# A change to a kernel

A Trainium2 kernel in raw Bass for eight cores. Each change is traced through the code before it is run; then its result is given, and at the end why.

## The inputs

From the reference program:

~~~python
D_MODEL = 1024
BATCH = 32
SEQ = 2048
DEPTH = 1
N_HEADS = 16
N_KV_HEADS = 4
HEAD_DIM = 64
D_ATTN = N_HEADS * HEAD_DIM
D_KV = N_KV_HEADS * HEAD_DIM
WINDOW = 128
BLOCK = 128
KSPAN = BLOCK + 2 * WINDOW
NEG_INF = -1e30
D_CONV = D_MODEL
CONV_WIDTH = 3
N_EXPERTS = 16
CAPACITY_FACTOR = 2
D_FF_EXPERT = 2048
DEEPNORM_ALPHA = (2.0 * DEPTH) ** 0.25
DEEPNORM_BETA = (8.0 * DEPTH) ** -0.25
LN_EPS = 1e-5
IN_SPLITS = (D_ATTN, D_KV, D_KV, D_CONV, D_CONV, D_CONV, D_MODEL, D_MODEL)
D_IN = sum(IN_SPLITS)
SPLIT_IDX = [int(c) for c in np.cumsum(IN_SPLITS)[:-1]]
def setup_inputs(seed: int = 0) -> dict:
    key = jax.random.key(seed)
    ks = jax.random.split(key, 18)
    f32 = jnp.float32
    nrm = lambda k, s: jax.random.normal(k, s, f32)
    L = DEPTH
    col_scale = np.ones((D_IN,), np.float32)
    col_scale[D_ATTN + D_KV:D_ATTN + 2 * D_KV] = DEEPNORM_BETA
    w_in = nrm(ks[3], (L, D_MODEL, D_IN)) * (D_MODEL ** -0.5) * jnp.asarray(col_scale)
    return {
        "x": nrm(ks[0], (BATCH, SEQ, D_MODEL)),
        "ln0_g": 1.0 + 0.02 * nrm(ks[1], (D_MODEL,)),
        "ln0_b": 0.02 * nrm(ks[2], (D_MODEL,)),
        "w_in": w_in,
        "conv_w": nrm(ks[4], (L, CONV_WIDTH, D_CONV)) * (CONV_WIDTH ** -0.5),
        "attn_sink": 0.5 * nrm(ks[5], (L, N_HEADS)),
        "w_attn_o": nrm(ks[6], (L, D_ATTN, D_MODEL)) * (D_ATTN ** -0.5) * DEEPNORM_BETA,
        "w_conv_o": nrm(ks[7], (L, D_CONV, D_MODEL)) * (D_CONV ** -0.5) * DEEPNORM_BETA,
        "w_out": nrm(ks[8], (L, D_MODEL, D_MODEL)) * (D_MODEL ** -0.5) * DEEPNORM_BETA,
        "ln1_g": 1.0 + 0.02 * nrm(ks[9], (L, D_MODEL)),
        "ln1_b": 0.02 * nrm(ks[10], (L, D_MODEL)),
        "w_router": nrm(ks[11], (L, D_MODEL, N_EXPERTS)) * (D_MODEL ** -0.5),
        "w_gate": nrm(ks[12], (L, N_EXPERTS, D_MODEL, D_FF_EXPERT)) * (D_MODEL ** -0.5),
        "w_up": nrm(ks[13], (L, N_EXPERTS, D_MODEL, D_FF_EXPERT)) * (D_MODEL ** -0.5),
        "w_down": nrm(ks[14], (L, N_EXPERTS, D_FF_EXPERT, D_MODEL)) * (D_FF_EXPERT ** -0.5) * DEEPNORM_BETA,
        "ln2_g": 1.0 + 0.02 * nrm(ks[15], (L, D_MODEL)),
        "ln2_b": 0.02 * nrm(ks[16], (L, D_MODEL)),
    }
~~~

## The kernel

This version passes the check below. Parts that the changes do not touch are left out, as marked.

~~~python
import numpy as np
import concourse.bass as bass
import concourse.mybir as mybir
from contextlib import ExitStack
from concourse.bass_utils import run_bass_kernel_spmd
F32 = mybir.dt.float32
BF16 = mybir.dt.bfloat16
I32 = mybir.dt.int32
U32 = mybir.dt.uint32
AF = mybir.ActivationFunctionType
ALU = mybir.AluOpType
D = 1024
SEQ = 2048
NT16 = SEQ // 128
NEXP = 16
CAP = 256
DFF = 2048
ALPHA = 2.0 ** 0.25
EPS = 1e-5
NCORES = 8
WBIG_COLS = 9728
OQ, OKV, OCONV, OE1, OE2, OWO = 0, 1024, 1536, 4608, 6656, 8704
NFS = 7
PPS = 27
def key_blocks(n):
    return [kb for kb in (n - 1, n, n + 1) if 0 <= kb < NT16]
class Program:
    def __init__(self, nseq):
        self.nseq = nseq
        self.steps = []
        self.seen = {}
        self.ordinal = {}
        self.held = {}
        self.bank_of = {}
        self.former = {}
        self.turn = {}
    def take(self, use, bank):
        self.bank_of[use] = bank
        self.former[use] = self.held.get(bank)
        self.held[bank] = use
    def next_bank(self, ring):
        i = self.turn.get(ring, 0)
        self.turn[ring] = i + 1
        return ring[i % len(ring)]
    def put(self, *st):
        k = st[0]
        self.seen[k] = self.seen.get(k, 0) + 1
        self.ordinal[st] = self.seen[k]
        self.steps.append(st)
        if k in ("q", "k", "v"):
            self.take(st + (0,), self.next_bank((0, 1, 2, 3)))
        elif k == "cv":
            self.take(st + (0,), st[4] if st[4] < 2 else 2 + (st[2] * 4 + st[3]) % 2)
        elif k == "p3":
            self.take(st + (0,), st[5])
        elif k == "qk":
            for kbi in range(len(key_blocks(st[2]))):
                self.take(st + (kbi,), self.next_bank((4, 5, 6)))
        elif k in ("pv", "otr", "xtr", "rt"):
            self.take(st + (0,), 7)
        elif k == "wo":
            self.take(st + (0,), 4)
            self.take(st + (1,), 5)
        elif k == "x1t":
            self.take(st + (0,), 6)
    def at(self, *st):
        return self.ordinal[st]
def spread(P, main, side):
    done = 0
    for i, st in enumerate(main):
        P.put(*st)
        upto = (i + 1) * len(side) // len(main)
        while done < upto:
            for x in side[done]:
                P.put(*x)
            done += 1
def order_of_work(nseq):
    P = Program(nseq)
    NJ = 2 * nseq
    def norm_out(s, t0, n, turn=None):
        side = [[("zl", s, t0), ("zl", s, t0 + 1)]]
        if turn is not None:
            side.append([("xr", turn, t0)])
        for t in range(t0, t0 + n + 1):
            last = t == t0 + n
            side.append([] if last else [("wo", s, t)])
            side.append([] if t == t0 else [("rt", s, t - 1)])
            side.append([] if t == t0 else [("ex", s, t - 1)])
            side.append([] if t == t0 else [("sm", s, t - 1)])
            if not last:
                side.append([("ln1b", s, t)])
                side.append([("xtr", turn, t)] if turn is not None else [])
                side.append([("x1b", s, t), ("x1t", s, t, 0)])
                side.append([("x1t", s, t, 1)] + ([("zl", s, t + 2)] if t + 2 < t0 + n else []))
                if turn is not None:
                    side.append([("xev", turn, t)] + ([("xr", turn, t + 1)] if t + 1 < t0 + n else []))
        return side
    def norm_in(s, t0, n):
        side = []
        for t in range(t0, t0 + n + 1):
            side.append([("ln0", s, t)] if t < t0 + n else [])
            side.append([])
            if t > t0:
                side.append([("ln0b", s, t - 1), ("x16", s, t - 1)] + ([("xl", s, t + 2)] if t + 2 < NT16 else []))
        return side
    def both(*sides):
        keyed = [(a + (b - a) * (i + 0.5) / len(x), g) for x, a, b in sides for i, g in enumerate(x)]
        return [g for _, g in sorted(keyed, key=lambda p: p[0])]
    def first_rows(t0, n):
        side = []
        for t in range(t0, t0 + n + 2):
            side.append([("xev", 0, t - 2)] if t >= t0 + 2 else [])
            side.append([("ln0", 0, t)] if t < t0 + n else [])
            if t0 < t <= t0 + n:
                side.append([("ln0b", 0, t - 1), ("x16", 0, t - 1)] + ([("xl", 0, t + 2)] if t + 2 < NT16 else []))
                side.append([("xtr", 0, t - 1)])
        return side
    def heads(s, n0, n1):
        side = []
        b0, b1 = 4 * n0, 4 * n1
        for b in range(b0, b1 + 3):
            if b < b1:
                side.append([("qk", s, b // 4, b % 4)])
            if b - 2 >= b0 and (b - 2) % 4 == 3:
                side.append([("otr", s, (b - 2) // 4)])
                side.append([("oev", s, (b - 2) // 4)])
            if b0 <= b - 1 < b1:
                side.append([("pv", s, (b - 1) // 4, (b - 1) % 4)])
                side.append([("on", s, (b - 1) // 4, (b - 1) % 4)])
        return side
    def load(p):
        if p < nseq * PPS:
            P.put("wl", p)
    def project(s, h):
        m = []
        for c in range(8):
            m += [("q", s, c, tg) for tg in (2 * h, 2 * h + 1)]
            if h == 1 and c % 4 == 3:
                m.append(("wl", s * PPS + 3 + c // 4))
        for j in range(2):
            m += [("k", s, j, tg) for tg in (2 * h, 2 * h + 1)]
        m += [("v", s, t) for t in range(8 * h, 8 * h + 8)]
        if h == 1:
            m.append(("wl", s * PPS + 5))
        return m
# ... lines 146 to 159 left out
    def merge(s, h):
        m = []
        for c in range(8):
            for tg in (2 * h, 2 * h + 1):
                m += [("p3", s, h, c, tg, i) for i in range(4)]
            p = s * PPS + 14 + 8 * h + c
            if p < nseq * PPS:
                m.append(("wl", p))
        return m
# ... lines 169 to 173 left out
        for st in g:
# ... lines 175 to 190 left out
        for st in x:
            P.put(*st)
    state = {"issued": 0}
    def want(i):
        while state["issued"] < min(NEXP * 8 - 4, i + 3):
            P.put("ml", state["issued"])
            state["issued"] += 1
# ... lines 198 to 224 left out
    def one_fin():
        i = ready.pop(0)
        if i % NT16 == 0:
            for m in range(NFS - 3):
                P.put("fl", i + m)
        if i % NT16 + NFS - 3 < NT16:
            P.put("fl", i + NFS - 3)
        if i >= 2:
            P.put("fo", i - 2)
        P.put("fs", i)
        if i >= 1:
            P.put("fc", i - 1)
# ... lines 237 to 249 left out
    while ready:
        one_fin()
    P.put("fc", nseq * NT16 - 1)
    P.put("fo", nseq * NT16 - 2)
    P.put("fo", nseq * NT16 - 1)
    return P
def build(nseq):
    NT = nseq * SEQ
    NJ = 2 * nseq
    NR = nseq * 16
    NG = NT // 8 // 128
    SOS = list(range(0, 256 * nseq, 512))
    nc = bass.Bass("TRN2", target_bir_lowering=False)
    P = order_of_work(nseq)
    at = P.at
    def din(name, shape, dt=F32):
        return nc.dram_tensor(name, shape, dt, kind="ExternalInput").ap()
# ... lines 267 to 279 left out
    out_d = nc.dram_tensor("out", [NT, D], F32, kind="ExternalOutput").ap()
    xn_d = nc.dram_tensor("xn_s", [NT, D], F32, kind="Internal").ap()
    x16_d = nc.dram_tensor("x16_s", [NT, D], BF16, kind="Internal").ap()
    x1b_d = nc.dram_tensor("x1b_s", [NT, D], BF16, kind="Internal").ap()
    acc_d = nc.dram_tensor("acc_s", [NT, D], F32, kind="Internal").ap()
    aff_d = nc.dram_tensor("aff_s", [64, SEQ], F32, kind="Internal").ap()
    ctx = ExitStack()
    ctx = ExitStack()
    with ctx:
        def sb(name, shape, dt):
            return ctx.enter_context(nc.sbuf_tensor("s_" + name, shape, dt))
        def sem(name):
            return ctx.enter_context(nc.semaphore(name))
# ... lines 293 to 315 left out
        ps_t = ctx.enter_context(nc.psum_tensor("p_ps", [128, 8, 512], F32))
        xnT = xnT_t[:, :].rearrange("p (c t) -> p c t", c=8)
        qv = bufQ_t[:, :].rearrange("p (n c t) -> p n c t", n=16, c=8)
        cvT = bufY_t[:, :].rearrange("p (h c t) -> p h c t", h=2, c=8)
        kT = kv_t[:, 0:4096].rearrange("p (c t) -> p c t", c=2)
# ... lines 321 to 335 left out
        turn_v = W_t[:, 5120:5376]
        turn_i = W_t[:, 5376:5632]
        both_v = W_t[:, 5632:5888].rearrange("p (a c) -> p a c", a=2)
        both_i = W_t[:, 5888:6144].rearrange("p (a c) -> p a c", a=2)
        pick = W_t[:, 2048:2176].rearrange("p (a c) -> p a c", a=2)
        best = W_t[:, 2176:2304].rearrange("p (a c) -> p a c", a=2)
        def Wf(off, n):
            return W_t[:, off:off + n]
        def Wb(off, n):
            return W_t[:, off:off + n].bitcast(BF16)
        def psb(b):
            return ps_t[:, b, :]
        def ps8b(b):
            return ps_t[:, b, :].bitcast(BF16).rearrange("p (c t) -> p c t", c=8)
        def xin(i):
            return Wf((i % 3) * 1024, 1024)
        def xn16(i):
            return Wb(3072 if i % 2 == 0 or i >= 16 else 5632, 512)
        def rows16(i):
            if i < 16:
                return xn16(i)
            return Wb(5632 if i % 16 < 8 else 3584 + (i % 2) * 512, 512)
        def out_area(i, off, n):
            t = bufQ_t if i % 16 < 8 else bufY_t
            o = (0 if i % 16 < 8 else 8192) + off
            return t[:, o:o + n]
        def zb(i):
            return out_area(i, (i % 2) * 2048, 2048).bitcast(F32)
        def x1T(i):
            return out_area(i, 4096, 2048).bitcast(F32).rearrange("p (c t) -> p c t", c=8)
        def x1b(i):
            return out_area(i, 6144 + (i % 2) * 1024, 1024)
        def merged(h):
            return (kv_t if h == 0 else bufY_t)[:, 0:8192].rearrange("p (c t) -> p c t", c=8)
        def expo(m):
            return Wf((m % 2) * 512, 512)
        def prob(m):
            return Wb(1024 + (m % 6) * 256, 256)
        def yatt(n):
            return Wb(2560 + (n % 2) * 512, 512)
        U0, YT = 3584, 5634
        def gate(i, a):
            return Wf(3584 + (2 * (i % 2) + a) * 512, 512)
        def fin(i):
            q = i % NFS
            if q == 0:
                return Wf(3072, 1024)
            if q < 3:
                return gb01[:, 1 + q, :]
            return bufQ_t[:, 8192 + (q - 3) * 2048:8192 + (q - 2) * 2048].bitcast(F32)
        def last_slot(i):
            if i < 2:
                v = xnT_t[:, i * 4096:(i + 1) * 4096]
            elif i == 2:
                v = emat_t[:, 0:4096]
            else:
                v = wo_t[:, 4096:8192]
            return v.rearrange("p (k f) -> p k f", k=8)
        def hlast(s):
            return bufQ_t[:, (s % 2) * 4096:(s % 2 + 1) * 4096].rearrange("p (c t) -> p c t", c=16)
        def ye(i):
            return Wf(1024 + (i % 2) * 1024, 1024)
        ex = sm_t[0:16, 0:128]
        rsm = sm_t[0:16, 128:256]
        affo = sm_t[0:16, 256:384]
        S = {}
        for n in ("pe_xtr pe_q pe_k pe_v pe_qk pe_pv pe_otr pe_p3 pe_cv pe_wo pe_x1t pe_rt pe_sm pe_tk pe_xgt pe_gu pe_dn "
                  "a_const a_x16 a_xev a_q a_exp a_oev a_ta a_tc a_cc a_cy a_x1b a_x1t a_ex a_val a_xgt a_gu a_dn a_f a_self "
                  "v_const v_mv0 v_c0 v_ln0 v_k v_v v_em v_on v_pa v_pc v_mg v_u v_cy v_z v_mv1 v_c1 v_ln1 v_aff v_idf v_idx v_xgt v_gu "
                  "v_fmv v_fce v_fin v_self "
                  "g_const g_rs0 g_rs1 g_ones g_rs g_self cgb cid x16s cst cstw cwo afs tk gb2s wds").split():
            S[n] = sem(n)
        wls = [sem("wl%d" % i) for i in range(3)]
        mls = [sem("ml%d" % i) for i in range(4)]
        wxs = [sem("wx%d" % i) for i in range(4)]
        xins = [sem("xin%d" % i) for i in range(3)]
        xrs = [sem("xr%d" % i) for i in range(2)]
        xns = [sem("xns%d" % i) for i in range(3)]
        xnr = [sem("xnr%d" % i) for i in range(2)]
        acs = [sem("acs%d" % i) for i in range(2)]
        x1s = [sem("x1s%d" % i) for i in range(2)]
        gas = [sem("ga%d" % i) for i in range(2)]
        scs = [sem("sc%d" % i) for i in range(2)]
        fls = [sem("fl%d" % i) for i in range(NFS)]
        fss = [sem("fs%d" % i) for i in range(NFS)]
        blk0, blk_group = {}, []
        for st in P.steps:
            if st[0] == "qk":
                blk0[st[1:]] = len(blk_group)
                blk_group += [at(*st)] * len(key_blocks(st[2]))
        def nth(st):
            if st[0] == "p3":
                return st[1] * 32 + st[2] * 16 + st[3] * 2 + st[4] % 2 + 1
            return st[1] * 32 + st[2] * 4 + st[3] + 1
        def emptied(use):
            st, sub = use[:-1], use[-1]
            k = st[0]
            if k == "cv":
# ... lines 434 to 436 left out
            if k == "qk":
                return S["a_exp"], blk0[st[1:]] + sub + 1
            if k == "pv":
                return S["v_on"], at("on", *st[1:])
            if k == "otr":
                return S["a_oev"], at("oev", *st[1:])
            if k == "xtr":
                return S["a_xev"], at("xev", *st[1:])
            if k == "rt":
                return S["v_aff"], at("sm", *st[1:])
            return {"q": S["a_q"], "k": S["v_k"], "v": S["v_v"], "wo": S["v_z"], "x1t": S["a_x1t"]}[k], at(*st)
        def bank(e, use):
            if P.former[use] is not None:
                e.wait_ge(*emptied(P.former[use]))
            return P.bank_of[use]
        def piece_user(p):
            s, i = divmod(p, PPS)
            if i < 2:
                return S["pe_q"], at("q", s, i * 4 + 3, 3)
            if i == 2:
                return S["pe_v"], at("v", s, 15)
            if i < 11:
                return S["pe_cv"], at("cv", s, i - 3, 3, 2)
            h, c = divmod(i - 11, 8)
            return S["pe_p3"], at("p3", s, h, c, 2 * h + 1, 3)
        def slot(p, n):
            return wsl_t[:, p % 3, 0:8 * n].rearrange("p (k f) -> p k f", k=8)
        def piece_in(p):
            return wls[p % 3], 16 * sum(2 if q % PPS >= 11 else 1 for q in range(p % 3, p + 1, 3))
        def mslot(m):
            t = wsl_t[:, m % 4, :] if m % 4 < 3 else wo_t[:, 0:4096]
            return t.rearrange("p (k f) -> p k f", k=8)
        def mpiece_in(m):
            return mls[m % 4], 16 * (m // 4 + 1)
        def group(e, out, pairs):
            n = len(pairs)
            ins = None
            for i, (l, r) in enumerate(pairs):
                ins = e.matmul(out, l, r, start=(i == 0), stop=(i == n - 1))
            return ins
        def pe(e):
            for st in P.steps:
                k = st[0]
                if k == "xtr":
                    s, t = st[1:]
                    i = s * 16 + t
                    if s == 0:
                        e.wait_ge(S["a_x16"], i + 1)
                    else:
                        e.wait_ge(xrs[t % 2], 16 * (8 * (s - 1) + t // 2 + 1))
                    if i == 0:
                        e.wait_ge(S["cid"], 16)
                    b = bank(e, st + (0,))
                    for c in range(8):
                        ins = e.transpose(ps8b(b)[:, c, :], rows16(i)[:, c * 128:(c + 1) * 128], identb[:, :])
                    ins.then_inc(S["pe_xtr"], 1)
                elif k == "q":
                    s, c, tg = st[1:]
                    p = s * PPS + c // 4
                    e.wait_ge(*piece_in(p))
                    e.wait_ge(S["a_xev"], s * 16 + tg * 4 + 4)
                    b = bank(e, st + (0,))
                    group(e, psb(b), [(slot(p, 512)[:, q, (c % 4) * 128:(c % 4 + 1) * 128], xnT[:, q, tg * 512:(tg + 1) * 512]) for q in range(8)]
                          ).then_inc(S["pe_q"], 1)
                elif k == "k":
                    s, j, tg = st[1:]
                    p = s * PPS + 2
                    e.wait_ge(*piece_in(p))
                    e.wait_ge(S["a_xev"], s * 16 + tg * 4 + 4)
                    b = bank(e, st + (0,))
                    group(e, psb(b), [(slot(p, 512)[:, q, j * 128:(j + 1) * 128], xnT[:, q, tg * 512:(tg + 1) * 512]) for q in range(8)]
                          ).then_inc(S["pe_k"], 1)
                elif k == "v":
                    s, t = st[1:]
                    e.wait_ge(S["a_xev"], s * 16 + t + 1)
                    b = bank(e, st + (0,))
                    group(e, ps_t[:, b, 0:256], [(xnT[:, q, t * 128:(t + 1) * 128], slot(s * PPS + 2, 512)[:, q, 256:512]) for q in range(8)]
                          ).then_inc(S["pe_v"], 1)
                elif k == "qk":
# ... lines 516 to 525 left out
                    for kbi, kb in enumerate(key_blocks(n)):
                        b = bank(e, st + (kbi,))
                        e.matmul(psb(b).rearrange("p (h t) -> p h t", h=4), kT[r0:r0 + 64, kc, kb * 128:(kb + 1) * 128],
                                 qv[r0:r0 + 64, n, c0:c0 + 4, :], start=True, stop=True).then_inc(S["pe_qk"], 1)
                elif k == "pv":
                    s, n, g = st[1:]
                    kbs = key_blocks(n)
# ... lines 533 to 540 left out
                    for r in range(4):
                        ins = group(e, ps_t[:, b, r * 65:r * 65 + 65], [(prob(b0 + i)[:, r * 128:(r + 1) * 128], vext[:, kb, g, :]) for i, kb in enumerate(kbs)])
                    ins.then_inc(S["pe_pv"], 1)
                elif k == "otr":
                    s, n = st[1:]
                    e.wait_ge(S["v_on"], at("on", s, n, 3))
                    b = bank(e, st + (0,))
                    for c in range(8):
                        ins = e.transpose(ps8b(b)[:, c, :], yatt(n)[:, c * 128:(c + 1) * 128], identb[:, :])
                    ins.then_inc(S["pe_otr"], 1)
                elif k == "cv":
# ... lines 552 to 557 left out
                elif k == "p3":
# ... lines 559 to 561 left out
                    if m == 1:
                        e.wait_ge(S["a_oev"], (s + 1) * 16)
                    if m == 3:
                        e.wait_ge(S["v_cy"], (s + 1) * 32)
                    b = bank(e, st + (0,))
                    w = slot(p, 512)[:, :, m * 128:(m + 1) * 128]
                    if m == 1:
                        group(e, psb(b).rearrange("p (n t) -> p n t", n=4), [(w[:, q, :], qv[:, tg * 4:tg * 4 + 4, q, :]) for q in range(8)]
                              ).then_inc(S["pe_p3"], 1)
                    elif m == 3:
# ... lines 572 to 574 left out
                elif k == "wo":
# ... lines 576 to 582 left out
                    ins.then_inc(S["pe_wo"], 1)
                elif k == "x1t":
                    s, t, a = st[1:]
                    i = s * 16 + t
# ... lines 587 to 590 left out
                    ins.then_inc(S["pe_x1t"], 1)
                elif k == "rt":
                    s, t = st[1:]
                    i = s * 16 + t
                    e.wait_ge(S["a_x1t"], 2 * i + 2)
                    b = bank(e, st + (0,))
                    group(e, ps_t[0:16, b, 0:128], [(wr_t[:, q, :], x1T(i)[:, q, :]) for q in range(8)]).then_inc(S["pe_rt"], 1)
                elif k == "sm":
                    s, t = st[1:]
                    i = s * 16 + t
                    e.wait_ge(S["a_ex"], i + 1)
                    e.matmul(ps_t[0:16, 7, 128:256], ones16[:, :], ex, start=True, stop=True).then_inc(S["pe_sm"], 1)
                elif k == "topk":
                    e.wait_ge(S["v_idf"], 1)
# ... lines 605 to 608 left out
                elif k == "xgt":
# ... lines 610 to 612 left out
                    if i == 1:
                        e.wait_ge(S["a_oev"], nseq * 16)
                        e.wait_ge(S["a_val"], 1)
                        e.wait_ge(S["v_idx"], 1)
# ... lines 617 to 623 left out
                    for c in range(8):
                        ins = e.transpose(ps8b(6 + j % 2)[:, c, :], xg[:, x % 2, j, c * 128:(c + 1) * 128], identb[:, :])
                    ins.then_inc(S["pe_xgt"], 1)
                elif k == "gu":
# ... lines 628 to 635 left out
                    for m, s_free in ((0, S["a_gu"]), (1, S["v_gu"])):
# ... lines 637 to 646 left out
                        if i == x * 16 * len(SOS) + 2 and x > 0:
                            e.wait_ge(S["a_dn"], x * NJ)
                        group(e, ps_t[:, b, 0:sn], [(wv[:, q, fc * 128:(fc + 1) * 128], xgT[:, q, so:so + sn]) for q in range(8)]
                              ).then_inc(S["pe_gu"], 1)
                elif k == "dn":
# ... lines 652 to 673 left out
        def act(e):
            n_self = 0
            for st in P.steps:
                k = st[0]
                if k == "x16":
# ... lines 679 to 687 left out
                    if s > 0 and t == 0:
                        e.wait_ge(S["v_cy"], s * 32)
                    e.activation(out=xn16(i), in_=xin(i), func=AF.Copy).then_inc(S["a_x16"], 1)
                elif k == "xev":
                    s, t = st[1:]
                    i = s * 16 + t
                    if s > 0 and t % 8 == 0:
                        e.wait_ge(S["pe_p3"], at("p3", s - 1, t // 8, 7, 1 + 2 * (t // 8), 3))
                    e.wait_ge(S["pe_xtr"], i + 1)
                    e.activation(out=xnT[:, :, t * 128:(t + 1) * 128], in_=ps8b(7), func=AF.Copy).then_inc(S["a_xev"], 1)
                elif k == "q":
                    s, c, tg = st[1:]
                    if at(*st) == 9:
                        e.wait_ge(S["cst"], 16 * 8)
                        e.activation(out=esink[:, :], in_=esink[:, :], func=AF.Exp).then_inc(S["a_const"], 1)
                    e.wait_ge(S["pe_q"], at(*st))
                    if s > 0 and c == 0 and tg == 0:
                        for a in range(2):
                            e.wait_ge(acs[a], 16 * (8 * (s - 1) + 4))
                            e.wait_ge(x1s[a], 16 * (8 * (s - 1) + 4))
                        e.wait_ge(S["pe_rt"], at("rt", s - 1, 7))
                    e.activation(out=qv[:, tg * 4:(tg + 1) * 4, c, :], in_=psb(P.bank_of[st + (0,)]).rearrange("p (n t) -> p n t", n=4),
                                 func=AF.Identity, scale=0.125).then_inc(S["a_q"], 1)
                elif k == "qk":
                    s, n, g = st[1:]
                    if n == 0 and g == 0:
                        for i in range(3):
                            e.wait_ge(xns[i], 16 * len(range(i, (s + 1) * 16, 3)))
                        e.wait_ge(S["a_x16"], (s + 1) * 16)
                    for kbi in range(len(key_blocks(n))):
                        m = blk0[(s, n, g)] + kbi
                        e.wait_ge(S["pe_qk"], m + 1)
                        if m >= 2:
                            e.wait_ge(S["v_em"], m - 1)
                        e.activation(out=expo(m), in_=psb(P.bank_of[st + (kbi,)]), func=AF.Exp).then_inc(S["a_exp"], 1)
                elif k == "oev":
                    s, n = st[1:]
                    e.wait_ge(S["pe_otr"], at("otr", s, n))
                    e.activation(out=qv[:, n, :, :], in_=ps8b(7), func=AF.Copy).then_inc(S["a_oev"], 1)
                elif k == "p3" and st[5] % 2 == 0:
                    s, h, c, tg, m = st[1:]
                    i = nth(st)
                    e.wait_ge(S["pe_p3"], at(*st))
                    if h == 0 and c == 0 and tg == 0:
                        e.wait_ge(S["v_cy"], (s + 1) * 32)
                    if i > 2:
                        e.wait_ge(S["v_mg"], i - 2)
                    e.activation(out=gate(i, m // 2), in_=psb(P.bank_of[st + (0,)]), func=AF.Tanh, scale=0.5).then_inc(S["a_ta" if m == 0 else "a_tc"], 1)
                elif k == "cv" and st[4] == 0:
                    s, c, tg, m = st[1:]
                    i = nth(st)
                    e.wait_ge(S["pe_cv"], at(*st))
                    if c == 0 and tg == 0:
                        e.wait_ge(S["v_mg"], s * 32)
                    if i > 3:
                        e.wait_ge(S["v_cy"], i - 3)
                    e.activation(out=Wf(U0 + 1 + tg * 512, 512), in_=psb(P.bank_of[st + (0,)]), func=AF.Copy).then_inc(S["a_cc"], 1)
                elif k == "cy":
                    s, c, tg = st[1:]
                    i = nth(st)
                    e.wait_ge(S["v_u"], i)
                    if i > 1:
                        e.wait_ge(S["v_cy"], i - 1)
                    e.activation(out=Wf(YT, 512), in_=Wf(U0 + tg * 512, 512), func=AF.Identity, scale=cw_t[:, c, 0:1]).then_inc(S["a_cy"], 1)
                elif k == "x1b":
                    s, t = st[1:]
                    i = s * 16 + t
                    e.wait_ge(S["v_ln1"], i + 1)
                    if i >= 2:
                        e.wait_ge(x1s[i % 2], 16 * (i // 2))
                    e.activation(out=x1b(i), in_=zb(i), func=AF.Copy).then_inc(S["a_x1b"], 1)
                elif k == "x1t":
                    s, t, a = st[1:]
                    i = s * 16 + t
                    e.wait_ge(S["pe_x1t"], at(*st))
                    if i > 0:
                        e.wait_ge(S["pe_rt"], i)
                    e.activation(out=x1T(i)[:, 4 * a:4 * a + 4, :], in_=psb(6).rearrange("p (c t) -> p c t", c=4), func=AF.Copy).then_inc(S["a_x1t"], 1)
                elif k == "ex":
                    s, t = st[1:]
                    i = s * 16 + t
                    e.wait_ge(S["pe_rt"], i + 1)
                    if i > 0:
                        e.wait_ge(S["v_aff"], i)
                    e.activation(out=ex, in_=ps_t[0:16, 7, 0:128], func=AF.Exp).then_inc(S["a_ex"], 1)
                elif k == "topk":
                    e.wait_ge(S["pe_tk"], 1)
                    e.activation(out=both_v, in_=ps_t[:, 0, 0:256].rearrange("p (a c) -> p a c", a=2), func=AF.Copy)
                    e.activation(out=both_i, in_=ps_t[:, 1, 0:256].rearrange("p (a c) -> p a c", a=2), func=AF.Copy).then_inc(S["a_val"], 1)
                elif k == "xgt":
                    x, j = st[1:]
                    if j % 2 == 0:
                        e.wait_ge(S["pe_xgt"], at(*st))
                        if j == 0 and x > 0:
                            e.wait_ge(S["pe_gu"], 2 * x * 16 * len(SOS))
                        e.activation(out=xgT[:, :, j * 128:(j + 1) * 128], in_=ps8b(6), func=AF.Copy).then_inc(S["a_xgt"], 1)
                elif k == "gu":
                    x, f, so = st[1:]
# ... lines 786 to 788 left out
                    if i > 2:
                        e.wait_ge(S["v_gu"], i - 2)
                    e.activation(out=Wf((i % 2) * 512, 512)[:, 0:sn], in_=ps_t[:, 2 * ((i - 1) % 2), 0:sn], func=AF.Silu).then_inc(S["a_gu"], 1)
                elif k == "dn":
                    x, j = st[1:]
# ... lines 794 to 798 left out
                    if i > 2:
                        e.wait_ge(scs[j % 2], 16 * ((i - 1) // 2))
                    e.activation(out=ye(j).rearrange("p (a f) -> p a f", a=2), in_=ps_t[:, b:b + 2, :], func=AF.Identity,
                                 scale=valT[:, half, col:col + 1]).then_inc(S["a_dn"], 1)
                elif k == "fs":
# ... lines 804 to 807 left out
                    if i >= 8:
                        e.wait_ge(S["v_fin"], i - 7)
                    e.activation(out=f, in_=f, func=AF.Identity, accum_out=st_t[:, q, 0:1]).then_inc(S["a_self"], 1)
                    n_self += 1
                    e.wait_ge(S["a_self"], n_self)
                    e.activation(out=Wb(4352, 512), in_=f, func=AF.Square, accum_out=st_t[:, q, 1:2]).then_inc(S["a_self"], 1)
                    n_self += 1
                    e.wait_ge(S["a_self"], n_self)
                    e.activation(out=st_t[:, q, 4:5], in_=st_t[:, q, 5:6], func=AF.Copy).then_inc(S["a_f"], 1)
        def dve(e):
            n_self = [0]
            def chain(ins):
                ins.then_inc(S["v_self"], 1)
                n_self[0] += 1
            def chained():
                e.wait_ge(S["v_self"], n_self[0])
            e.wait_ge(S["cgb"], 16)
            for st in P.steps:
# ... lines 826 to 846 left out
                elif k == "k":
# ... lines 848 to 859 left out
                    if s > 0 and j == 0 and tg == 0:
                        e.wait_ge(S["pe_wo"], at("wo", s - 1, 7))
                    e.tensor_copy(kT[:, j, tg * 512:(tg + 1) * 512], psb(P.bank_of[st + (0,)])).then_inc(S["v_k"], 1)
                elif k == "v":
                    s, t = st[1:]
                    e.wait_ge(S["pe_v"], at(*st))
                    e.tensor_copy(vext[:, t, :, 0:64], ps_t[:, P.bank_of[st + (0,)], 0:256].rearrange("p (g e) -> p g e", g=4)).then_inc(S["v_v"], 1)
                elif k == "qk":
                    s, n, g = st[1:]
                    for kbi, kb in enumerate(key_blocks(n)):
                        m = blk0[(s, n, g)] + kbi
                        e.wait_ge(S["a_exp"], m + 1)
                        if m >= 6:
                            e.wait_ge(S["pe_pv"], blk_group[m - 6])
                        e.tensor_tensor(out=prob(m).rearrange("p (h t) -> p h t", h=4), in0=expo(m).rearrange("p (h t) -> p h t", h=4),
                                        in1=emat[:, kb - n + 1, 4 * g:4 * g + 4, :], op=ALU.mult).then_inc(S["v_em"], 1)
                elif k == "on":
                    s, n, g = st[1:]
                    i = at(*st)
                    den = den_t[:, i % 2, 0:4]
                    rden = den_t[:, i % 2, 4:8]
                    ov = ps_t[:, 7, 0:260].rearrange("p (h e) -> p h e", h=4)
                    e.wait_ge(S["pe_pv"], at("pv", s, n, g))
                    if i == 1:
                        e.wait_ge(S["v_const"], 1)
                    if i > 8:
                        e.wait_ge(S["pe_otr"], (i - 1) // 4 - 1)
                    chain(e.tensor_tensor(out=den, in0=ov[:, :, 64], in1=esink[:, 4 * g:4 * g + 4], op=ALU.add))
                    chained()
                    chain(e.reciprocal(out=rden, in_=den))
                    chained()
                    e.tensor_tensor(out=yatt(n)[:, g * 256:(g + 1) * 256].rearrange("p (h e) -> p h e", h=4), in0=ov[:, :, 0:64],
                                    in1=rden.unsqueeze(2).to_broadcast([128, 4, 64]), op=ALU.mult).then_inc(S["v_on"], 1)
                elif k == "p3" and st[5] % 2 == 1:
                    s, h, c, tg, m = st[1:]
                    i = nth(st)
                    g = gate(i, m // 2)
                    e.wait_ge(S["a_ta" if m == 1 else "a_tc"], i)
                    e.wait_ge(S["pe_p3"], at(*st))
                    e.scalar_tensor_tensor(out=g, in0=g, scalar=1.0, in1=psb(P.bank_of[st + (0,)]), op0=ALU.add, op1=ALU.mult
                                           ).then_inc(S["v_pa" if m == 1 else "v_pc"], 1)
                    if m == 3:
                        e.wait_ge(S["v_pa"], i)
                        e.wait_ge(S["v_pc"], i)
                        if c == 0 and tg == 0:
                            e.wait_ge(S["pe_pv"], at("pv", s, 15, 3))
                        e.tensor_tensor(out=merged(h)[:, c, (tg % 2) * 512:(tg % 2 + 1) * 512], in0=gate(i, 0), in1=gate(i, 1), op=ALU.add
                                        ).then_inc(S["v_mg"], 1)
                elif k == "cv" and st[4] == 1:
# ... lines 909 to 916 left out
                    u = Wf(U0 + 1 + tg * 512, 512)
                    e.tensor_tensor(out=u, in0=u, in1=psb(P.bank_of[st + (0,)]), op=ALU.mult).then_inc(S["v_u"], 1)
                elif k == "cvo":
                    s, c, tg = st[1:]
# ... lines 921 to 937 left out
                    e.tensor_tensor(out=cvT[:, tg // 2, c, (tg % 2) * 512:(tg % 2 + 1) * 512], in0=yt,
                                    in1=psb(P.bank_of[("cv", s, c, tg, 2, 0)]), op=ALU.mult).then_inc(S["v_cy"], 1)
                elif k == "wo":
                    s, t = st[1:]
# ... lines 942 to 946 left out
                    e.scalar_tensor_tensor(out=z.rearrange("p (a f) -> p a f", a=2), in0=z.rearrange("p (a f) -> p a f", a=2), scalar=ALPHA,
                                           in1=ps_t[:, 4:6, :], op0=ALU.mult, op1=ALU.add).then_inc(S["v_z"], 1)
                    e.wait_ge(S["v_z"], i + 1)
                    e.bn_stats(out=st_t[:, q, 0:6], in_=z[:, 0:512])
# ... lines 951 to 964 left out
                elif k == "sm":
                    s, t = st[1:]
                    i = s * 16 + t
                    e.wait_ge(S["pe_sm"], i + 1)
                    chain(e.reciprocal(out=rsm, in_=ps_t[0:16, 7, 128:256]))
                    chained()
                    if i > 0:
# ... lines 972 to 1004 left out
                elif k == "xgt":
                    x, j = st[1:]
                    if j % 2 == 1:
                        e.wait_ge(S["pe_xgt"], at(*st))
                        if j == 1 and x > 0:
                            e.wait_ge(S["pe_gu"], 2 * x * 16 * len(SOS))
                        e.tensor_copy(xgT[:, :, j * 128:(j + 1) * 128], ps8b(7)).then_inc(S["v_xgt"], 1)
                elif k == "gu":
                    x, f, so = st[1:]
# ... lines 1014 to 1163 left out
        def sp(e):
            e.dma_start(out=gb01[:, 0:2, :], in_=gb_d[:, 0:2 * D].rearrange("p (a d) -> p a d", a=2)).then_inc(S["cgb"], 16)
            for st in P.steps:
                k = st[0]
                if k == "xl":
# ... lines 1169 to 1173 left out
                    if s > 0 and t == 0:
                        e.wait_ge(S["pe_otr"], at("otr", s - 1, 15))
                    e.dma_start(out=xin(i), in_=x_d[i * 128:(i + 1) * 128, :]).then_inc(xins[i % 3], 16)
                    if i == 7:
                        for dst, src in ((gb01[:, 2:4, :], gb_d[:, 2 * D:4 * D].rearrange("p (a d) -> p a d", a=2)), (identf[:, :], ident_d),
                                         (wr_t[:, :, :], wr_d.rearrange("p (k e) -> p k e", k=8)),
                                         (cw_t[:, :, :], cw_d.rearrange("p (c w) -> p c w", c=8)), (esink[:, :], sink_d), (ones16[:, :], ones_d),
                                         (offs_t[0:64, :], offs_d), (offs_t[64:128, :], offs_d)):
                            e.dma_start(out=dst, in_=src).then_inc(S["cst"], 16)
                elif k == "x16":
                    s, t = st[1:]
                    i = s * 16 + t
                    e.wait_ge(S["v_ln0"], i + 1)
                    e.dma_start(out=xn_d[i * 128:(i + 1) * 128, :], in_=xin(i)).then_inc(xns[i % 3], 16)
                    if s > 0:
                        e.wait_ge(S["a_x16"], i + 1)
                        e.dma_start(out=x16_d[i * 128:(i + 1) * 128, :], in_=xn16(i)).then_inc(S["x16s"], 16)
                elif k == "xr":
                    s, t = st[1:]
                    i = s * 16 + t
                    e.wait_ge(S["x16s"], 16 * (i - 15))
                    if t == 0:
                        e.wait_ge(S["v_cy"], s * 32)
                        e.wait_ge(S["pe_xtr"], s * 16)
                    elif t < 8:
                        e.wait_ge(S["pe_xtr"], i)
                    elif t < 10:
                        e.wait_ge(S["v_mg"], s * 32)
                    else:
                        e.wait_ge(S["pe_xtr"], i - 1)
                    e.dma_start(out=rows16(i), in_=x16_d[i * 128:(i + 1) * 128, :]).then_inc(xrs[t % 2], 16)
                elif k == "zl":
                    s, t = st[1:]
                    i = s * 16 + t
                    e.wait_ge(xns[i % 3], 16 * (i // 3 + 1))
                    if t % 8 < 2:
                        e.wait_ge(S["pe_p3"], at("p3", s, t // 8, 7, 1 + 2 * (t // 8), 3))
                    else:
                        e.wait_ge(acs[i % 2], 16 * (i // 2))
                        e.wait_ge(S["pe_x1t"], 2 * (i - 1))
                        e.wait_ge(S["a_x1b"], i - 1)
                    e.dma_start(out=zb(i), in_=xn_d[i * 128:(i + 1) * 128, :]).then_inc(xnr[i % 2], 16)
                elif k == "x1b":
                    s, t = st[1:]
                    i = s * 16 + t
                    e.wait_ge(S["v_ln1"], i + 1)
                    e.dma_start(out=acc_d[i * 128:(i + 1) * 128, :], in_=zb(i)).then_inc(acs[i % 2], 16)
                    e.wait_ge(S["a_x1b"], i + 1)
                    e.dma_start(out=x1b_d[i * 128:(i + 1) * 128, :], in_=x1b(i)).then_inc(x1s[i % 2], 16)
                elif k == "sm":
                    s, t = st[1:]
                    i = s * 16 + t
                    e.wait_ge(S["v_aff"], i + 1)
                    e.dma_start(out=aff_d[s * 16:(s + 1) * 16, t * 128:(t + 1) * 128], in_=affo).then_inc(S["afs"], 16)
                elif k == "topk":
                    e.wait_ge(S["afs"], 16 * nseq * 16)
                    for i in range(3):
                        e.wait_ge(xns[i], 16 * len(range(i, nseq * 16, 3)))
                    e.wait_ge(S["pe_pv"], at("pv", nseq - 1, 15, 3))
                    for h in range(2):
                        e.dma_start(out=aff_all[64 * h:64 * h + 64, :], in_=aff_d[:, h * 1024:(h + 1) * 1024]).then_inc(S["tk"], 16)
                    e.dma_start(out=gb2, in_=gb_d[:, 4 * D:6 * D].rearrange("p (a d) -> p a d", a=2)).then_inc(S["gb2s"], 16)
                elif k == "fl":
                    i = st[1]
                    if i % NT16 == 0:
                        for z in range(2):
                            e.wait_ge(scs[z], 16 * ((NEXP - 1) * nseq + i // NT16 + 1))
                    if i == 0:
                        e.wait_ge(S["pe_dn"], (NEXP - 1) * NJ)
# ... lines 1243 to 1245 left out
                elif k == "fo":
                    i = st[1]
                    e.wait_ge(S["v_fin"], i + 1)
                    e.dma_start(out=out_d[i * 128:(i + 1) * 128, :], in_=fin(i)).then_inc(fss[i % NFS], 16)
            nf = nseq * NT16
            for z in range(NFS):
                e.wait_ge(fss[z], 16 * len(range(z, nf, NFS)))
# ... lines 1253 to 1259 left out
def _alibi_table():
    slopes = (2.0 ** (-8.0 * np.arange(1, 17) / 16)).astype(np.float64)
    j = np.arange(128)[:, None]
    i = np.arange(128)[None, :]
    E = np.zeros((128, 3, 16, 128), np.float32)
    for typ, dist in enumerate((128 + i - j, np.abs(i - j), 128 + j - i)):
        valid = dist <= 128
        for h in range(16):
            E[:, typ, h, :] = np.where(valid, np.exp(-slopes[h] * dist), 0.0)
    return E.reshape(128, -1)
# ... lines 1270 to 1309 left out
_NC_CACHE = {}
def kernel(**inputs):
    x = np.asarray(inputs["x"], np.float32)
    B = x.shape[0]
# ... lines 1314 to 1327 left out
~~~

## The check

Each version is built for the chip and then run in the instruction-level simulator with its race detector on. The run must end, and the outputs must be finite and agree with the reference within bounds. A version can fail by a data race, a semaphore race, a deadlock, NaN or inf, wrong values, a read of memory that it has not written, or a refusal by the build. The simulator fills memory that was never written with NaN and refuses most reads of bytes that still belong to an earlier tile.

## Change 1, to the kernel above

~~~diff
--- before.py
+++ after.py
@@ -48,15 +48,17 @@
         self.ordinal[st] = self.seen[k]
         self.steps.append(st)
         if k in ("q", "k", "v"):
-            self.take(st + (0,), self.next_bank((0, 1, 2, 3)))
+            self.take(st + (0,), self.next_bank((0, 1, 2)))
         elif k == "cv":
-            self.take(st + (0,), st[4] if st[4] < 2 else 2 + (st[2] * 4 + st[3]) % 2)
+            self.take(st + (0,), 1 if st[4] == 1 else 2 * (st[3] % 2))
         elif k == "p3":
             self.take(st + (0,), st[5])
         elif k == "qk":
             for kbi in range(len(key_blocks(st[2]))):
                 self.take(st + (kbi,), self.next_bank((4, 5, 6)))
-        elif k in ("pv", "otr", "xtr", "rt"):
+        elif k in ("pv", "otr"):
+            self.take(st + (0,), self.next_bank((3, 7)))
+        elif k in ("xtr", "rt"):
             self.take(st + (0,), 7)
         elif k == "wo":
             self.take(st + (0,), 4)
@@ -80,7 +82,7 @@
     def norm_out(s, t0, n, turn=None):
         side = [[("zl", s, t0), ("zl", s, t0 + 1)]]
         if turn is not None:
-            side.append([("xr", turn, t0)])
+            side.append([("xr", turn, 0 if t0 == 0 else 9)])
         for t in range(t0, t0 + n + 1):
             last = t == t0 + n
             side.append([] if last else [("wo", s, t)])
@@ -90,10 +92,14 @@
             if not last:
                 side.append([("ln1b", s, t)])
                 side.append([("xtr", turn, t)] if turn is not None else [])
-                side.append([("x1b", s, t), ("x1t", s, t, 0)])
-                side.append([("x1t", s, t, 1)] + ([("zl", s, t + 2)] if t + 2 < t0 + n else []))
+                side.append([])
+                side.append([("x1t", s, t, 0)])
                 if turn is not None:
-                    side.append([("xev", turn, t)] + ([("xr", turn, t + 1)] if t + 1 < t0 + n else []))
+                    side.append([("xev", turn, t)])
+                    ahead = t + 1 if t0 == 0 else t + 2
+                    side[-1] += [("xr", turn, ahead)] if ahead <= 8 or 9 < ahead < NT16 else []
+                side.append([("x1t", s, t, 1)])
+                side.append([("x1b", s, t)] + ([("zl", s, t + 2)] if t + 2 < t0 + n else []))
         return side
     def norm_in(s, t0, n):
         side = []
@@ -354,7 +360,7 @@
         def rows16(i):
             if i < 16:
                 return xn16(i)
-            return Wb(5632 if i % 16 < 8 else 3584 + (i % 2) * 512, 512)
+            return Wb(5632 if i % 16 < 9 else 3584 + (i % 2) * 512, 512)
         def out_area(i, off, n):
             t = bufQ_t if i % 16 < 8 else bufY_t
             o = (0 if i % 16 < 8 else 8192) + off
@@ -409,7 +415,13 @@
         mls = [sem("ml%d" % i) for i in range(4)]
         wxs = [sem("wx%d" % i) for i in range(4)]
         xins = [sem("xin%d" % i) for i in range(3)]
-        xrs = [sem("xr%d" % i) for i in range(2)]
+        xrs = [sem("xr_y"), sem("xr_even"), sem("xr_odd")]
+        def xr_count(s, t):
+            if t < 9:
+                return xrs[0], 16 * (9 * (s - 1) + t + 1)
+            if t % 2 == 0:
+                return xrs[1], 16 * (3 * (s - 1) + (t - 8) // 2)
+            return xrs[2], 16 * (4 * (s - 1) + (t - 7) // 2)
         xns = [sem("xns%d" % i) for i in range(3)]
         xnr = [sem("xnr%d" % i) for i in range(2)]
         acs = [sem("acs%d" % i) for i in range(2)]
@@ -483,7 +495,7 @@
                     if s == 0:
                         e.wait_ge(S["a_x16"], i + 1)
                     else:
-                        e.wait_ge(xrs[t % 2], 16 * (8 * (s - 1) + t // 2 + 1))
+                        e.wait_ge(*xr_count(s, t))
                     if i == 0:
                         e.wait_ge(S["cid"], 16)
                     b = bank(e, st + (0,))
@@ -723,7 +735,7 @@
                 elif k == "oev":
                     s, n = st[1:]
                     e.wait_ge(S["pe_otr"], at("otr", s, n))
-                    e.activation(out=qv[:, n, :, :], in_=ps8b(7), func=AF.Copy).then_inc(S["a_oev"], 1)
+                    e.activation(out=qv[:, n, :, :], in_=ps8b(P.bank_of[("otr", s, n, 0)]), func=AF.Copy).then_inc(S["a_oev"], 1)
                 elif k == "p3" and st[5] % 2 == 0:
                     s, h, c, tg, m = st[1:]
                     i = nth(st)
@@ -878,7 +890,7 @@
                     i = at(*st)
                     den = den_t[:, i % 2, 0:4]
                     rden = den_t[:, i % 2, 4:8]
-                    ov = ps_t[:, 7, 0:260].rearrange("p (h e) -> p h e", h=4)
+                    ov = ps_t[:, P.bank_of[("pv", s, n, g, 0)], 0:260].rearrange("p (h e) -> p h e", h=4)
                     e.wait_ge(S["pe_pv"], at("pv", s, n, g))
                     if i == 1:
                         e.wait_ge(S["v_const"], 1)
@@ -1195,13 +1207,13 @@
                     if t == 0:
                         e.wait_ge(S["v_cy"], s * 32)
                         e.wait_ge(S["pe_xtr"], s * 16)
-                    elif t < 8:
+                    elif t < 9:
                         e.wait_ge(S["pe_xtr"], i)
-                    elif t < 10:
+                    elif t < 11:
                         e.wait_ge(S["v_mg"], s * 32)
                     else:
                         e.wait_ge(S["pe_xtr"], i - 1)
-                    e.dma_start(out=rows16(i), in_=x16_d[i * 128:(i + 1) * 128, :]).then_inc(xrs[t % 2], 16)
+                    e.dma_start(out=rows16(i), in_=x16_d[i * 128:(i + 1) * 128, :]).then_inc(xr_count(s, t)[0], 16)
                 elif k == "zl":
                     s, t = st[1:]
                     i = s * 16 + t
~~~

### Trace

1. The hunks in order.
 - `put`: the q/k/v ring shrinks from banks 0-3 to 0-2. cv uses bank 1 for m=1 and 0 or 2 by tg parity for m=0 and m=2. pv/otr rotate over (3, 7). xtr/rt stay on 7.
 - `norm_out`: the first `xr` for t0=8 becomes row 9. x1t/x1b are reordered, and `xr` is issued up to two rows ahead in the second half.
 - `rows16`: row 8 moves to the W_t area at 5632.
 - `xrs`: three semaphores with `xr_count`.
 - PE `xtr`: waits on `xr_count`.
 - ACT `oev` and DVE `on`: read the recorded bank.
 - SP `xr`: wait thresholds and semaphore choice.

2. cv banks. Per (c, tg), with m=0, 1, 2 put in some order, `take` gives 2*(tg%2) to both m=0 and m=2. For tg=0, m=0 takes bank 0 and m=2 takes bank 0 with former = the m=0 use. `bank` waits on `emptied` for that use. The cv branch of `emptied` is partly left out; a_cc for m=0 is the natural value. ACT reads m=0 with `psb(P.bank_of[st + (0,)])`, then increments a_cc. Does m=2 waiting for a_cc form a cycle? ACT's m=0 copy waits `pe_cv` of m=0, v_mg, and v_cy at i-3. With i-3, the m=2 results needed are of earlier units, so no cycle on printed lines. DVE cvo reads `bank_of[("cv", s, c, tg, 2, 0)]`, which follows the table. Next tg=2, m=0 takes bank 0 with former = m=2 of tg=0, freed by v_cy of that unit. If PE issues m=0 of tg=2 before cvo of tg=0 runs, PE waits for cvo. cvo of tg=0 may need neighbouring u of tg=1 (the convolution), whose banks are 2 and 1, already issued in tg order. It would stall only if it needed tg=2, which a three-tap filter over 512 columns does not. The order inside `convolve` is left out.

3. p3 uses banks 0..3 by m, and pv/otr now use bank 3. Former uses are tracked by `held`, so the first p3 m=3 waits for the last pv or otr on 3 via v_on or a_oev. If heads is interleaved with p3, does the wait point backward? `take` runs in program order, so former is always an earlier step; all engines walk P.steps, and the release is by the same step's consumer or a later `oev`/`on`/`sm`/`xev`/`cvo` step. For pv: `on` follows immediately in the side lists. For otr: `oev` is the next side group, and between them main steps may be put. With ring (3,7), the order is otr, oev, pv, on. A main step between otr and oev that takes bank 3 would make PE wait on a_oev, and ACT reaches oev after its main step, such as p3 m=0. If the main step between were p3 m=3 itself: PE waits a_oev; ACT skips m=3 (odd) and reaches oev; DVE at p3 m=3 waits pe_p3, while oev needs only pe_otr. It closes.

4. `rt` holds bank 7 and is released by v_aff of `sm`; PE `sm` writes bank 7 columns 128:256 without `bank`. Between rt and sm of one tile, could another step take 7? The former route gives a wait on v_aff at `sm`. Such a take would make PE wait on `sm` before PE issues its own `sm`: deadlock. In norm_out the sequence is rt(t-1), ex, sm, ln1b, xtr. `xtr` of the turn comes after sm, and pv/otr come through `heads`. Is heads paired with norm_out? The passing code put pv on 7 under the same constraint, and now pv uses 7 only half the time, so no new exposure.

5. pv/otr against xtr on bank 7. In sequence 0, `first_rows` puts xtr at t-1 and xev at t-2 in the next trip, then xtr: xev precedes the next xtr. Former is tracked, and `xev` reads `ps8b(7)`, consistent with take. In norm_out the order is xtr(t), [], x1t 0, xev, x1t 1, x1b, then wo, rt(t), ex, sm. rt's former is xtr; a_xev precedes. Fine.
 Main-side projection q/k/v on banks 0-2 does not meet bank 3 or 7. Every consumer of q, k, v uses bank_of: a_q, v_k, v_v lines do so.

6. The `v_on` counts. `on` is DVE in order; den_t is indexed by i%2 and yatt is guarded by pe_otr. `on` with i>8 waits pe_otr at (i-1)//4-1: for i=9, 1. Unchanged. PE may now write the next pv on bank 3 while DVE reads 7: different banks, so no collision.
 PE's wait for prob is left out. The wait on bank `former` once also ordered successive pv by v_on; who leaned on that? `otr` waits v_on at("on", s, n, 3) explicitly. `oev` writes qv[:, n], over which qk of block n read; pe_otr follows pe_qk in PE order. esink, vext: unaffected.

7. `xr` sequence for turn s≥1. First half norm_out t0=0, n=8: xr 0 first; after xev t, ahead = t+1, emitted if ≤8: t=0..7 gives 1..8. So row 8 is loaded in the first half. Second half t0=8: first xr 9; after xev(8): ahead=10; xev(9): 11; ... xev(13): 15; xev(14): 16 not <16; So 9..15 each once. Total 16, all before their xtr: xr 9 at start, before xtr 9. Good.

8. Counts. t<9: sem xr_y, 9 per sequence: 9(s-1)+t+1. Evens 10, 12, 14: 3 per sequence, (t-8)//2 = 1, 2, 3. Odds 9..15: (t-7)//2 = 1, 2, 3, 4. They match. One outstanding per semaphore? xr_y: xr t+1 waits pe_xtr ≥ i (i=s*16+t+1), which means xtr t is done, which waited on the previous load. Evens: xr 12 waits pe_xtr ≥ i-1 = s*16+11, xtr 10 done. Odds: 11 waits pe_xtr at i-1 = 16s+10 as well? The code: `elif t < 11` covers only 9 and 10 with v_mg; 11 uses pe_xtr ≥ 16s+10, i.e. rows 0..9 done. That frees slot 1, and row 9's load was waited. Good.
 Across sequences, xr_y: t=0 waits pe_xtr ≥ s*16, so all earlier transposes are done. Odd 9 of s+1 follows through xr's SP order.

9. Slots. 5632 words for rows 0..8: 512 words, 5632..6143. Row 8's load waits pe_xtr ≥ 16s+8, row 7's transpose done. Does anything else write 5632 while row 8 sits from first half to the second-half xtr 8? Conv's `YT` at 5634 and `U0` at 3584 belong to sequence s-1, and xr 0 waits `v_cy` ≥ s*32, so that conv is done. Gates end at 3584 + 2048 = 5632, `expo`/`prob`/`yatt` stay below 3584, and `xn16(i)` for i≥16 sits at 3072. Row 8 is untouched, provided conv s comes only after the projection of s reads xnT.

10. Rows 9 and 10 take 4096 and 3584, inside the old gate range; both wait `v_mg` ≥ s*32. Row 11 reuses 4096 after row 9's transpose. It closes.
 Row 8's load waits `x16s` ≥ 16*(i-15), now issued at the end of the first half instead of the start of the second. SP walks one list, so `x16` of row 8 must be put before it. The placement of norm_in is in left-out lines; the value itself still counts row 8 as 9 transfers for s=1.

11. x1b after x1t. PE x1t reads zb, written by ln1b, earlier in the list. ACT x1t 0 waits `pe_x1t`, and `bank` for x1t 1 waits a_x1t of x1t 0, put before it. `zl(t+2)` waits acs, `pe_x1t` ≥ 2(i-1) and `a_x1b` ≥ i-1; all of these belong to tile t, put earlier or in the same group after x1b. For t0=0, i=2: a_x1b ≥ 1, which is tile 0. The acs DMA for tile t precedes zl in SP order. `rt` waits a_x1t 2i+2, and both x1t steps precede it. No circular wait.

12. Expert stage: `topk` and `gu` use fixed banks. Bank 3's final holder is p3 m=3, as before, since heads precede merge's m=1 wait on a_oev. Row 7's last uses are rt/sm with v_aff. That reading of "row 7" should be bank 7.

13. Forecast. The riskiest new access is cv m=0 taking the bank that m=2 of tg-2 held. `e.wait_ge(*emptied(P.former[use]))` orders it, and it stays free of a cycle if `convolve` puts cvo(tg-2) ahead of it, an unseen placement. A deadlock there is the leading alternative, followed by the early xr 8. All printed counts, slots and banks agree, so a pass is expected.

Verdict before the run: it passes the check (chance of passing: 78 in 100).

### Result

The version passed the check. It also gave the right result on a Trainium2 chip.

## Why change 1 passed

A near version failed with a semaphore race:

~~~text
SemaphoreRace: PE (I-4989) waits for semaphore $192 xr0 >= 80, which can be met by SP (I-59896) (incremented it to 80) and also by SP (I-59918) (incremented it to 96): on hardware the wait may pass after either.
~~~

From that version to this one:

~~~diff
--- before.py
+++ after.py
@@ -416,5 +416,11 @@
         wxs = [sem("wx%d" % i) for i in range(4)]
         xins = [sem("xin%d" % i) for i in range(3)]
-        xrs = [sem("xr%d" % i) for i in range(2)]
+        xrs = [sem("xr_y"), sem("xr_even"), sem("xr_odd")]
+        def xr_count(s, t):
+            if t < 9:
+                return xrs[0], 16 * (9 * (s - 1) + t + 1)
+            if t % 2 == 0:
+                return xrs[1], 16 * (3 * (s - 1) + (t - 8) // 2)
+            return xrs[2], 16 * (4 * (s - 1) + (t - 7) // 2)
         xns = [sem("xns%d" % i) for i in range(3)]
         xnr = [sem("xnr%d" % i) for i in range(2)]
@@ -490,5 +496,5 @@
                         e.wait_ge(S["a_x16"], i + 1)
                     else:
-                        e.wait_ge(xrs[t % 2], 16 * (8 * (s - 1) + t // 2 + 1))
+                        e.wait_ge(*xr_count(s, t))
                     if i == 0:
                         e.wait_ge(S["cid"], 16)
@@ -1208,5 +1214,5 @@
                     else:
                         e.wait_ge(S["pe_xtr"], i - 1)
-                    e.dma_start(out=rows16(i), in_=x16_d[i * 128:(i + 1) * 128, :]).then_inc(xrs[t % 2], 16)
+                    e.dma_start(out=rows16(i), in_=x16_d[i * 128:(i + 1) * 128, :]).then_inc(xr_count(s, t)[0], 16)
                 elif k == "zl":
                     s, t = st[1:]
~~~

The easiest place to break is the moved row 8. Its load is now put in the first half, and beyond `x16s` row 10's load waits only for `e.wait_ge(S["v_mg"], s * 32)`, because `elif t < 11` covers it. Nothing makes SP hold row 10 until PE has consumed row 8. In the kernel before the change, row 10 fell under `e.wait_ge(S["pe_xtr"], i - 1)`, that is 16s+9, so row 8 was already transposed.

The near version kept `xrs[t % 2]`. For s=1, row 8 waits for 16*(0+4+1)=80 and row 10 raises the same semaphore to 96. This matches the message: `xr0 >= 80` can be met by the increment to 80 or the one to 96; by the counts these are rows 8 and 10.

`xr_count` puts row 8 on `xr_y` (144 for s=1) and row 10 on `xr_even` (16). Within each semaphore a load waits for the previous row's transpose: `xr_y` by `pe_xtr` at i, row 12 by 16s+11, row 11 by 16s+10. Row 0 of the next sequence waits for `pe_xtr` at s*16.

The rule comes from the message and from the Trainium skill's DMA page: two DMAs in flight should not share a counting semaphore when a wait counts only one of them.

The trace in hindsight. The forecast was right. Step 8 decided it: it counted each of the three semaphores and showed one outstanding load on each, which is what the near version lacked. Recounted: row 8 gives 144 for s=1, evens 16, 32, 48, odds 16 to 64. Step 13 named the cv bank as riskiest; the near run shows the exposed place was row 8's load beside row 10's. Steps 2 and 13 rested on left-out lines, the cv branch of `emptied` and `convolve`; step 4 did not see whether `heads` is paired with `norm_out` and argued from the passing version; step 10 left the placement of `norm_in` unseen. The pass settles these doubts for the simulator, and the right result on the chip is reported too.

To carry over. When a change moves a DMA earlier, or relaxes the wait ahead of a later one, check every semaphore the two share: where a wait counts the earlier load but not the later one, the later load's increment must be ordered after that wait or after the increments it counts, or the two need separate semaphores.
